# A change to a kernel

A Trainium2 kernel in Tile. Each change is traced through the code before it is run; then its result is given, and at the end why.

## The inputs

From the reference program:

~~~python
D_MODEL = 1024
BATCH = 1
SEQ = 512
DEPTH = 2
N_MIXERS = 2
CHUNK = 64
RMS_EPS = 1e-6
RWKV_HEAD = 64
RWKV_HEADS = D_MODEL // RWKV_HEAD
DECAY_LORA = max(32, int(round(1.8 * D_MODEL ** 0.5 / 32)) * 32)
A_LORA = max(32, int(round(1.8 * D_MODEL ** 0.5 / 32)) * 32)
GATE_LORA = max(32, int(round(0.6 * D_MODEL ** 0.8 / 32)) * 32)
GN_EPS = 64e-5
N_SHIFT_MIX = 6
SGU_BLOCK = 128
D_SGU = D_MODEL
SGU_GROUPS = 8
SGU_GROUP_DIM = D_SGU // SGU_GROUPS
LN_EPS = 1e-5
D_FF = -(-8 * D_MODEL // (3 * 256)) * 256
N_A = (DEPTH + 1) // N_MIXERS + (0 if N_MIXERS == 2 else 0)
N_B = DEPTH // N_MIXERS
kernel_name = "rwkv7_sgu_interleaved_sandwich_trunk"
_drawn_inputs = setup_inputs
def setup_inputs(seed: int = 0) -> dict:
    key = jax.random.key(seed)
    ks = jax.random.split(key, 32)
    D = D_MODEL
    nrm = lambda k, shape, scale: jax.random.normal(k, shape, jnp.float32) * scale
    return {
        "x": nrm(ks[0], (BATCH, SEQ, D), 1.0),
        "norm_gains": 1.0 + nrm(ks[1], (DEPTH, 4, D), 0.1),
        "rwkv_mix": jax.random.uniform(ks[2], (N_A, N_SHIFT_MIX, D), jnp.float32),
        "rwkv_w_rkv": nrm(ks[3], (N_A, 3, D, D), D ** -0.5),
        "rwkv_w0": jax.random.uniform(ks[4], (N_A, D), jnp.float32, -6.5, -1.5),
        "rwkv_w1": nrm(ks[5], (N_A, D, DECAY_LORA), D ** -0.5),
        "rwkv_w2": nrm(ks[6], (N_A, DECAY_LORA, D), 0.5 * DECAY_LORA ** -0.5),
        "rwkv_a0": nrm(ks[7], (N_A, D), 0.1),
        "rwkv_a1": nrm(ks[8], (N_A, D, A_LORA), D ** -0.5),
        "rwkv_a2": nrm(ks[9], (N_A, A_LORA, D), 0.5 * A_LORA ** -0.5),
        "rwkv_g1": nrm(ks[10], (N_A, D, GATE_LORA), D ** -0.5),
        "rwkv_g2": nrm(ks[11], (N_A, GATE_LORA, D), GATE_LORA ** -0.5),
        "rwkv_k_k": 0.85 + nrm(ks[12], (N_A, D), 0.05),
        "rwkv_k_a": 1.0 + nrm(ks[13], (N_A, D), 0.05),
        "rwkv_r_k": -0.04 + nrm(ks[14], (N_A, RWKV_HEADS, RWKV_HEAD), 0.02),
        "rwkv_gn_w": 1.0 + nrm(ks[15], (N_A, D), 0.1),
        "rwkv_gn_b": nrm(ks[16], (N_A, D), 0.02),
        "rwkv_w_o": nrm(ks[17], (N_A, D, D), D ** -0.5),
        "sgu_w_in": nrm(ks[18], (N_B, D, 2 * D_SGU), D ** -0.5),
        "sgu_b_in": nrm(ks[19], (N_B, 2 * D_SGU), 0.02),
        "sgu_ln_w": 1.0 + nrm(ks[20], (N_B, D_SGU), 0.1),
        "sgu_ln_b": nrm(ks[21], (N_B, D_SGU), 0.02),
        "sgu_ws": nrm(ks[22], (N_B, SGU_GROUPS, SGU_BLOCK, SGU_BLOCK), SGU_BLOCK ** -0.5),
        "sgu_bs": 1.0 + nrm(ks[23], (N_B, SGU_GROUPS, SGU_BLOCK), 0.1),
        "sgu_w_out": nrm(ks[24], (N_B, D_SGU, D), D_SGU ** -0.5),
        "ffn_w_gate": nrm(ks[25], (DEPTH, D, D_FF), D ** -0.5),
        "ffn_w_up": nrm(ks[26], (DEPTH, D, D_FF), D ** -0.5),
        "ffn_w_down": nrm(ks[27], (DEPTH, D_FF, D), D_FF ** -0.5),
    }
def setup_inputs(seed=0):
    import zlib
    import numpy as np
    out = dict(_drawn_inputs(seed))
    spreads = {}
    factors = {'rwkv_w1': 3.001,
     'rwkv_w2': 2.974,
     'rwkv_gn_b': 2.967,
     'sgu_b_in': 4.129,
     'sgu_ln_b': 7.808}
    for name, (base, spread) in spreads.items():
        noise = np.random.default_rng([zlib.crc32(name.encode()), seed]).standard_normal(out[name].shape)
        drawn = base * np.exp(spread * noise) if base else spread * noise
        out[name] = __import__('jax').numpy.asarray(drawn.astype(out[name].dtype))
    for name, factor in factors.items():
        out[name] = (out[name] * factor).astype(out[name].dtype)
    return out
~~~

## The kernel

This version passes the check below. Parts that the changes do not touch are left out, as marked.

~~~python
from contextlib import ExitStack
import concourse.bass as bass
import concourse.tile as tile
from concourse import mybir
from concourse.masks import make_identity
F32 = mybir.dt.float32
F32R = mybir.dt.float32r
I32 = mybir.dt.int32
AF = mybir.ActivationFunctionType
ALU = mybir.AluOpType
P = 128
T = 512
D = 1024
KT = D // P
TT = T // P
H2 = 8
C = 64
NC = T // C
DFF = 2816
NJ = DFF // P
RMS_EPS = 1e-6
# ... lines 22 to 30 stand in the diff
    def __init__(self, ctx, tc, ins, out):
        self.ctx, self.tc, self.nc = ctx, tc, tc.nc
        self.i = ins
        self.out = out
        nc = tc.nc
        ep = ctx.enter_context
        self.const = ep(tc.tile_pool(name="const", bufs=1))
        self.wp = ep(tc.tile_pool(name="wp", bufs=2))
        self.xp = ep(tc.tile_pool(name="xp", bufs=TT))
        self.f0p = ep(tc.tile_pool(name="f0p", bufs=2))
        self.gp = ep(tc.tile_pool(name="gp", bufs=2))
        self.sm = ep(tc.tile_pool(name="sm", bufs=4))
        self.sp = ep(tc.tile_pool(name="sp", bufs=1))
        self.wx, self.nw = None, 0
        self.side = nc.vector
        self.ps = ep(tc.tile_pool(name="ps", bufs=1, space=bass.MemoryType.PSUM))
        self.tags, self.turn = BANKS_RWKV, {}
        self.ident = self.const.tile([P, P], F32, name="ident")
        make_identity(nc, self.ident)
    def bank(self, tag, name):
        use = self.tags[tag]
        n = self.turn.get(use, 0)
        self.turn[use] = n + 1
        return self.ps.tile([P, 512], F32, name=name, tag=f"b{use[n % len(use)]}", bufs=1)
    def pa(self, name="pa"):
        return self.bank("pa", name)
    def pb(self, name="pb"):
        return self.bank("pb", name)
    def accs(self, half):
        return [self.bank("h1" if half else "h0", "acc") for _ in range(TT)]
    def slot(self, shape, dt, name, tag="s"):
        if tag == "x":
            return self.sx.tile(shape, dt, name=name, tag="x", bufs=XSLOTS)
        return self.sp.tile(shape, dt, name=name, tag="s", bufs=SLOTS)
    def split(self, hi, lo, src):
        self.nc.scalar.copy(hi, src)
        self.nc.vector.tensor_tensor(lo, src, hi.bitcast(F32), op=ALU.subtract)
    def weight(self, src, pool=False):
        nc = self.nc
        shape = [P] + list(src.shape[1:])
        raw = self.wp.tile(shape, F32, name="wraw", tag="wraw", bufs=2)
        nc.sync.dma_start(out=raw, in_=src)
        self.nw += 1
        wp = self.wx if self.wx and self.nw % 2 else self.wp
        hi = wp.tile(shape, F32R, name="whi", tag="whi", bufs=2)
        lo = wp.tile(shape, F32R, name="wlo", tag="wlo", bufs=2)
        if pool:
            nc.scalar.copy(hi, raw)
            nc.gpsimd.tensor_tensor(lo, raw, hi.bitcast(F32), op=ALU.subtract)
        else:
            self.split(hi, lo, raw)
        return hi, lo
    def mm3(self, out, lhs, rhs, start, stop):
        mm = self.nc.tensor.matmul
        mm(out, lhs[0], rhs[0], start=start, stop=False)
        mm(out, lhs[0], rhs[1], start=False, stop=False)
        mm(out, lhs[1], rhs[0], start=False, stop=stop)
    def rsqrt(self, ss, n, scale, eps):
        nc, sm = self.nc, self.sm
# ... lines 90 to 97 left out
        for _ in range(3):
# ... lines 99 to 102 left out
    def bcast_row(self, row):
        t = self.gp.tile([P, D], F32, name="gain", tag="gain", bufs=2)
        self.nc.gpsimd.dma_start(out=t, in_=row.partition_broadcast(P))
        return t
    def small(self, name):
        return self.sm.tile([P, 1], F32, name=name, tag=name, bufs=6 if name in ("rc", "rh") else 4)
# ... lines 109 to 128 left out
    def rows_T(self, xt, sums, bank):
# ... lines 130 to 133 left out
        for q in range(2):
            pt = bank("ptr")
# ... lines 136 to 140 left out
    def prenorm(self, col):
        hT = []
        def step(tt, xt, sums):
# ... lines 144 to 146 left out
            for kt, src in self.rows_T(xt, sums, lambda n: self.bank("tr", n)):
                g = self.vec[col][:, kt:kt + 1]
                hi, lo = hT[kt][:, 0, tok], hT[kt][:, 1, tok]
# ... lines 150 to 153 left out
        for tt in range(TT):
            junk = self.sm.tile([P, D], F32, name="hn", tag="hn", bufs=2)
            step(tt, xts[tt], [self.sumsq(xts[tt][:, c:c + 512], junk[:, c:c + 512]) for c in (0, 512)])
    def out_proj(self, acts, wrows, nk, row, xts, store=None, tail=6, step=None):
        nc = self.nc
        v = nc.vector
        gain = self.bcast_row(row)
        f0, part = [], []
        nu = nk // 2
        for half in range(2):
            cols = slice(half * 512, half * 512 + 512)
            acc = self.accs(half)
            def mms(k, tt, w):
                tok = slice(tt * P, (tt + 1) * P)
                hi, lo = acts(k)
                self.mm3(acc[tt], (hi[:, tok], lo[:, tok]), w, k == 0, k == nk - 1)
            def unit(u):
                hi, lo = self.weight(wrows(u)[:, :, cols])
                return [(hi[:, j, :], lo[:, j, :]) for j in range(2)]
            late = tail // 2 if half else 0
# ... lines 174 to 183 left out
            for tt in range(TT):
                hn = self.sm.tile([P, D], F32, name="hn", tag="hn", bufs=2)
                lo, hi = hn[:, 0:512], hn[:, 512:1024]
# ... lines 187 to 189 left out
                        ft = self.f0p.tile([P, 2, 512], F32, name="f0", tag="f0", bufs=2)
# ... lines 191 to 233 left out
    def load_features(self):
# ... lines 235 to 240 left out
        for li in range(2):
            for n in (0, 2):
                names.append((f"g{li}{n}", i["norm_gains"][li, n].rearrange("(k p) -> k p", p=P), KT))
        rows = self.sm.tile([P, D], F32, name="frows", tag="hn", bufs=2)[:, 0:P]
        self.vec, at = {}, 0
        vecT = self.const.tile([P, P], F32, name="vecT")
        for n, src, cnt in names:
            nc.sync.dma_start(out=rows[at:at + cnt, :], in_=src)
            self.vec[n] = vecT[:, at:at + cnt]
            at += cnt
        pt = self.pa("vt")
        nc.tensor.transpose(pt[:, 0:P], rows, self.ident)
        nc.vector.tensor_copy(vecT, pt[:, 0:P])
    def rwkv(self, nxt):
        nc, i, tc = self.nc, self.i, self.tc
        v, a, g = nc.vector, nc.scalar, nc.gpsimd
        mm = nc.tensor.matmul
        with ExitStack() as ctx:
            ep = ctx.enter_context
# ... lines 260 to 280 stand in the diff
            g.memset(mk2, 1.0)
            for r in (0, 64):
                for j, op in ((0, ALU.is_gt), (1, ALU.is_ge)):
                    g.affine_select(out=mk2[r:r + 64, j, :], in_=mk2[r:r + 64, j, :], compare_op=op,
                                    fill=0.0, base=0, pattern=[[1, C]], channel_multiplier=-1)
            rmask = rp.tile([P, NC, C], mybir.dt.bfloat16, name="rmask")
            g.memset(rmask, 1.0)
            g.memset(rmask[:, :, 0:1], 0.0)
            bones = rp.tile([P, P], F32, name="bones")
# ... lines 290 to 292 left out
            halfb = rp.tile([P, 2, KT], F32, name="halfb")
            v.tensor_scalar(halfb[:, 0, :], self.vec["rwkv_w0"], 0.5, None, op0=ALU.mult)
            v.tensor_scalar(halfb[:, 1, :], self.vec["rwkv_a0"], -0.5, None, op0=ALU.mult)
            hka = rp.tile([P, 2, KT], F32, name="hka")
# ... lines 297 to 302 left out
            hsel = rp.tile([P, 2], F32, name="hsel")
# ... lines 304 to 322 left out
            def to_h(tt, xt, sums):
                for kt, src in self.rows_T(xt, sums, lambda n: self.bank("pl", n)):
                    dst = h[kt // 2][:, kt % 2, 1 + tt * P:1 + (tt + 1) * P]
# ... lines 326 to 335 left out
            v.tensor_scalar(omix, self.vec["mix"], -1.0, 1.0, op0=ALU.mult, op1=ALU.add)
            mixv = lambda c, kt: self.vec["mix"][:, c * KT + kt:c * KT + kt + 1]
            omixv = lambda c, kt: omix[:, c * KT + kt:c * KT + kt + 1]
            def mixed(c, kt):
                t = e("xs")
                a.activation(t, hk(kt), AF.Copy, scale=omixv(c, kt))
                v.scalar_tensor_tensor(t, hs(kt), mixv(c, kt), t, op0=ALU.mult, op1=ALU.add)
                return t
            def mixed_split(c, nx):
                r = []
                for kt in range(KT):
                    t = mixed(c, kt)
                    if kt < nx:
                        s = xslot("xsx", [P, 2, T], F32R)
                    else:
                        s = s4("xsp", [P, 2, T], F32R)
                    self.split(s[:, 0, :], s[:, 1, :], t)
# ... lines 353 to 358 stand in the diff
                v.tensor_tensor(t, w1, mv.broadcast_to([P, KT, 2, 64]), op=ALU.mult)
            acc = self.bank("pt", "lora")
            for j, src in enumerate((hk, hs)):
                for kt in range(KT):
                    mm(acc, w1m[j][:, kt].rearrange("p j n -> p (j n)"), src(kt), start=j == 0 and kt == 0,
                       stop=j == 1 and kt == KT - 1)
            hf = el("hf")
            a.activation(hf[0:64], acc[0:64], AF.Tanh)
            v.tensor_copy(hf[64:128], acc[64:128])
            hid = rp.tile([P, 2, T], F32R, name="hid")
# ... lines 369 to 383 stand in the diff
                g1h, g1l = self.weight(i["rwkv_g1"][0].rearrange("(kt p) n -> p kt n", p=P)[:, :, 0:P])
                g1b = e2("g1b", (P, KT, 32))
                nc.sync.dma_start(out=g1b, in_=i["rwkv_g1"][0].rearrange("(kt p) n -> p kt n", p=P)[:, :, P:160])
                g1s = e2("g1s", (P, KT, 64), F32R)
                self.split(g1s[:, :, 0:32], g1s[:, :, 32:64], g1b)
                accA, accB = self.pb("gA"), self.pb("gB")
                for kt in range(KT):
                    xg = mixed(5, kt)
                    xgs = s4("xgs", [P, 2, T], F32R)
                    self.split(xgs[:, 0, :], xgs[:, 1, :], xg)
                    self.mm3(accA, (g1h[:, kt, :], g1l[:, kt, :]), (xgs[:, 0, :], xgs[:, 1, :]), kt == 0, kt == KT - 1)
                    if kt:
                        mm(accB[0:32], g1s[:, kt, 0:32], xgs[:, 1, :], start=False, stop=False)
                    mm(accB[0:64], g1s[:, kt, :], xgs[:, 0, :], start=kt == 0, stop=kt == KT - 1)
                    if kt == 0:
                        mm(accB[0:32], g1s[:, kt, 0:32], xgs[:, 1, :], start=False, stop=False)
                sgf = e("sgf")
                a.activation(sgf, accA, AF.Tanh, scale=0.5)
                v.tensor_scalar(sgf, sgf, 0.5, 0.5, op0=ALU.mult, op1=ALU.add)
                self.split(sg[:, 0, :], sg[:, 1, :], sgf)
                sb = e("sgbf")
                a.copy(sb[0:32], accB[32:64])
                v.tensor_tensor(sb[0:32], sb[0:32], accB[0:32], op=ALU.add)
                a.activation(sb[0:32], sb[0:32], AF.Tanh, scale=0.5)
                v.tensor_scalar(sb[0:32], sb[0:32], 0.5, 0.5, op0=ALU.mult, op1=ALU.add)
# ... lines 409 to 416 stand in the diff
                        hi, lo = self.weight(wrkv[2].rearrange("(u j p) n -> u p j n", p=P, j=4)[u][:, :, cols])
                        for j in range(4):
                            kt = 4 * u + j
                            for tt in range(TT):
                                tok = slice(tt * P, (tt + 1) * P)
                                self.mm3(acc[tt // 2][:, (tt % 2) * 256:(tt % 2) * 256 + 256],
                                         (xs[kt][:, 0, tok], xs[kt][:, 1, tok]), (hi[:, j, :], lo[:, j, :]),
                                         kt == 0 and tt % 2 == 0, kt == KT - 1 and tt % 2 == 1)
                    for n in range(2):
                        t = e("vev")
                        a.copy(t, acc[n])
                        nc.sync.dma_start(out=Vd.rearrange("(n j p) f -> n p j f", p=P, j=2)[n][:, :, cols],
                                          in_=t.rearrange("p (j f) -> p j f", j=2))
            fv = lambda n, p: self.vec[n][:, p:p + 1]
            def small_split(name, src_fn, b):
                raw = rp.tile([P, 2 * P], F32, name=name, tag="ss_raw", bufs=1)
                src_fn(raw, slice(b * 2 * P, (b + 1) * 2 * P))
                hi = rp.tile([P, 2 * P], F32R, name=name + "h", tag="ss_hi", bufs=2)
                lo = rp.tile([P, 2 * P], F32R, name=name + "l", tag="ss_lo", bufs=2)
                self.split(hi, lo, raw)
                return hi, lo
            def load_wa2(raw, cs):
                nc.sync.dma_start(out=raw[0:64], in_=i["rwkv_w2"][0][:, cs])
# ... lines 440 to 466 stand in the diff
                Ppf = Pp.rearrange("p q c t -> p (q c) t")
                g.memset(Ppf[:, :, 0:1], 1.0)
                a.activation(Ppf[:, :, 1:C + 1], flat(cum).rearrange("p (c t) -> p c t", t=C), AF.Exp, scale=-DECAY)
# ... lines 470 to 476 stand in the diff
                g.tensor_tensor(flat(kp), flat(kp), flat(k), op=ALU.mult)
# ... lines 478 to 484 stand in the diff
                a.activation(flat(ri), flat(ri), AF.Exp, scale=-0.5)
# ... lines 486 to 556 stand in the diff
                g.tensor_tensor(LAs, LAs, m16.unsqueeze(1).unsqueeze(3).broadcast_to([P, 16, 4, 16]), op=ALU.mult)
                LXd, Dmd = diag(LX), diag(Dm)
                for j in range(15):
                    n = 15 - j
                    tm = rp.tile([P, 2, 64], F32, name="tm", tag="tm", bufs=1)
                    tv = tm[:, :, 0:n * (j + 1)].rearrange("p b (i c) -> p b i c", c=j + 1)
# ... lines 563 to 579 stand in the diff
                quarters = [(64 * hd + 32 * x, hd, x) for hd in q2 for x in q2]
                Qp = self.bank("pt", "Qp")
                for u in range(16):
                    for z, hd, x in quarters:
                        mm(Qp[z:z + 32, u * 32:(u + 1) * 32], LAu[z:z + 32, u, 32 * x:32 * x + 32], Dn[z:z + 32, u, x, :],
                           start=True, stop=True)
                Qs = el("Qs", (P, 16, 32))
                v.tensor_tensor(Qs, Qp.rearrange("p (u s) -> p u s", s=32), id32.unsqueeze(1).broadcast_to([P, 16, 32]), op=ALU.add)
                Np = self.bank("pt", "Np")
                Tp = self.bank("pt", "Tp")
                for u in range(16):
                    for z, hd, x in quarters:
                        if x == 0:
                            mm(Np[z:z + 32, u * 32:(u + 1) * 32], Dt[z:z + 32, u, x, :], Qs[z:z + 32, u, :], start=True, stop=True)
# ... lines 594 to 602 left out
                Q2p = self.bank("pt", "Q2p")
                for u in range(16):
                    for z in (0, 64):
                        mm(Q2p[z + 32:z + 64, u * 32:(u + 1) * 32], LAu[z:z + 32, u, 32:64], Dn2[z:z + 32, u, :],
                           start=True, stop=True)
                Q2 = el("Q2", (P, 16, 32))
                a.copy(Q2[32:64].rearrange("p u s -> p (u s)"), Q2p[32:64, :])
                v.tensor_copy(Q2[96:128].rearrange("p u s -> p (u s)"), Q2p[96:128, :])
                T2p = self.bank("pt", "T2p")
                for u in range(16):
                    for hd in q2:
                        z = 64 * hd
                        mm(T2p[z:z + 32, u * 32:(u + 1) * 32], Q2[z + 32:z + 64, u, :], bdT[z + 32:z + 64, u, hd, 32:64],
                           start=True, stop=True)
                for hd, cp in ((0, a.copy), (1, v.tensor_copy)):
# ... lines 618 to 624 stand in the diff
                    a.copy(mt.rearrange("p c f -> p (c f)"), mp)
                    for hd in range(2):
                        rows, other = head[hd], head[1 - hd]
                        gh = self.bank("pt", "gh")
# ... lines 629 to 641 stand in the diff
                    for hd in range(2):
                        nc.sync.dma_start(out=su[64 * (1 - hd):64 * (1 - hd) + 64, :, hd, :], in_=vv[:, :, hd, :])
                        if c == 0:
                            g.memset(su[64 * hd:64 * hd + 64, :, hd, :], 0.0)
                    return su
                su = new_su(0)
                for c in range(NC):
                    hh, cc = c // 4, c % 4
# ... lines 650 to 672 stand in the diff
                        su = nsu
                return Y
            def group_norm(b, o, Y, tts):
                n, n4 = len(tts), 4 * len(tts)
                ts = slice(tts[0], tts[-1] + 1)
                last = b == 3
                m = v if last else g
                fs = slice(b * 2 * P, (b + 1) * 2 * P)
                y4 = Y[:, ts].rearrange("p t q (h v) -> p (t q h) v", h=2)
                yf = Y[:, ts].rearrange("p t q f -> p t (q f)")
                mu = self.sm.tile([P, n4], F32, name="mu", tag="mu", bufs=2)
                v.tensor_reduce(mu, y4, axis=mybir.AxisListType.X, op=ALU.add)
                v.tensor_scalar(mu, mu, 1.0 / 64, None, op0=ALU.mult)
                v.tensor_tensor(y4, y4, mu.unsqueeze(2).broadcast_to([P, n4, C]), op=ALU.subtract)
                sq = self.sm.tile([P, n4, C], F32, name="hn", tag="hn", bufs=2)
# ... lines 688 to 695 left out
                for q in range(2):
                    g.tensor_tensor(Vn[:, :, q], Vn[:, :, q],
                                    o["BN"][:, ts, q].unsqueeze(3).broadcast_to([P, n, 2, C]), op=ALU.mult)
                gw = self.gnw[:, fs].unsqueeze(1).broadcast_to([P, n, 2 * P])
                gb = self.gnb[:, fs].unsqueeze(1).broadcast_to([P, n, 2 * P])
                vf = Vn.rearrange("p t q h v -> p t (q h v)")
                g.tensor_tensor(vf, vf, gb, op=ALU.add)
                m.tensor_tensor(yf, yf, gw, op=ALU.mult)
                v.tensor_tensor(yf, yf, vf, op=ALU.add)
            def finish(b, o, Y):
                for tts in ((0, 1), (2, 3)) if b == 3 else ((0, 1, 2, 3),):
                    group_norm(b, o, Y, tts)
                fs = slice(b * 2 * P, (b + 1) * 2 * P)
                gh, gl = small_split("g2", load_g2, b)
                raw = rp.tile([96, 2 * P], F32, name="g2r", tag="ss_raw", bufs=1)
                for r in (0, 32, 64):
                    nc.sync.dma_start(out=raw[r:r + 32], in_=i["rwkv_g2"][0][P:160, fs])
# ... lines 713 to 763 stand in the diff
                nc.sync.dma_start(out=xts[t], in_=i["x"][0, t * P:(t + 1) * P, :])
            wo = i["rwkv_w_o"][0].rearrange("(u j p) n -> u p j n", p=P, j=2)
            hT, step = self.prenorm("g02") if nxt else (None, None)
            self.out_proj(acts, lambda u: wo[u], KT, i["norm_gains"][0, 1], xts, tail=4, step=step)
            return xts, hT
    def sgu(self, xts, hT, step):
        nc, i = self.nc, self.i
        v, a, g = nc.vector, nc.scalar, nc.gpsimd
        mm = nc.tensor.matmul
# ... lines 773 to 777 left out
        for q in range(2):
            pt = self.pa("wst")
# ... lines 780 to 785 left out
        for half in range(2):
            cols = slice(D + half * 512, D + half * 512 + 512)
            hc = slice(half * 512, half * 512 + 512)
            acc = self.accs(half)
            for u in range(4):
                hi, lo = self.weight(w_in.rearrange("(u j p) n -> u p j n", p=P, j=2)[u][:, :, cols], pool=half == 0)
# ... lines 792 to 803 left out
        for tt in range(TT):
# ... lines 805 to 814 left out
        for m in range(KT):
            hi, lo = self.weight(w_in.rearrange("(kt p) n -> p kt n", p=P)[:, :, m * P:(m + 1) * P])
            acc = self.pa("u")
# ... lines 818 to 822 left out
        for m in range(8):
            acc = self.pa("s")
# ... lines 825 to 835 left out
def build(tc, ins, out, only=None):
    with ExitStack() as ctx:
# ... lines 838 to 847 left out
        if only != "rwkv":
            k.tags = BANKS
            k.fp = ctx.enter_context(tc.tile_pool(name="fp", bufs=1))
            k.wx = ctx.enter_context(tc.tile_pool(name="wx", bufs=2))
# ... lines 852 to 891 left out
~~~

## The check

Each version is built for the chip and then run in the instruction-level simulator with its race detector on. The run must end, and the outputs must be finite and agree with the reference within bounds. A version can fail by a data race, a semaphore race, a deadlock, NaN or inf, wrong values, a read of memory that it has not written, or a refusal by the build. The simulator fills memory that was never written with NaN and refuses most reads of bytes that still belong to an earlier tile. Tile gives a tile its slot at its first write; tiles of one tag take their slots in the order in which the code first writes them, while other ready work may be reordered; a deadlock over slots is found when the kernel is built. The race detector takes semaphore waits and drains, with what follows from them, as order. Queue order serves between TensorE's matmuls and transposes, except in the row-tile case below; on another engine it does not order a compute instruction's write after an earlier compute instruction's read, whatever the distance. It also counts as data races, when nothing orders them, two engines on one PSUM bank and 32-partition quadrant, reads included; two matmuls from different row tiles of one tiling mode into one bank and quadrant; and two Pool instructions in which different Q7 cores both read or both write the same 16 partitions, the cores being counted from each operand's start partition. A wait on an engine's compute instruction covers its earlier compute instructions. Most reads of SBUF or PSUM bytes last written under another tensor's name are refused, padding included.

## Change 1, to the kernel above

~~~diff
--- before.py
+++ after.py
@@ -22,9 +22,12 @@
 GN_EPS = 64e-5
 LN_EPS = 1e-5
 LN_HALF = -0.6931471805599453
-BANKS_RWKV = dict(pa=(0,), pl=(1, 2), pt=(3, 4), pb=(5, 6), pf=(7,), h0=(0, 1, 2, 3), h1=(4, 7, 5, 6), tr=(1, 2))
+BANKS_RWKV = dict(pa=(0,), pl=(1, 2), pt=(3, 4), pb=(5, 6), pe=(0, 7, 3, 4), us=(0,), yp=(7,), mp=(5,), pf=(6,),
+                  h0=(0, 1, 2, 3), h1=(4, 7, 5, 6), tr=(1, 2))
 BANKS = dict(pa=(3, 0, 4, 7), pb=(1, 2, 5, 6), h0=(1, 2, 5, 6), h1=(3, 0, 4, 7), tr=(1, 2, 5, 6))
 SLOTS = 17
+E2 = 7
+PLAN = "P0 P1 E0 P2 E1 P3 E2 E3 X0 F0 V0 V1 F1 B0 V2 V3 S0 F2 B1 N0 S1 F3 B2 N1 S2 B3 N2 S3 N3".split()
 XSLOTS = 13
 DECAY = 0.5 * 0.6065306597126334
 class Trunk:
@@ -260,21 +263,19 @@
             rp = ep(tc.tile_pool(name="rp", bufs=1))
             dp = ep(tc.tile_pool(name="dp", bufs=1, space=bass.MemoryType.DRAM))
             Vd = dp.tile([T, D], F32, name="Vd")
-            kd = dp.tile([KT, P, T], F32, name="kd")
-            rd = dp.tile([KT, P, T], F32, name="rd")
+            sa = [dp.tile([2, P, 2, T], F32, name="sa") for _ in range(4)]
+            sb = [dp.tile([P, 2, NC, 2, C], F32, name="sb") for _ in range(4)]
             od = dp.tile([KT, P, T], F32, name="od")
             def e(name, shape=(P, T), dt=F32):
                 return rp.tile(list(shape), dt, name=name, tag="e", bufs=2)
             def el(name, shape=(P, T), dt=F32):
                 return rp.tile(list(shape), dt, name=name, tag="el", bufs=2)
             def e2(name, shape=(P, 2, T), dt=F32):
-                return rp.tile(list(shape), dt, name=name, tag="e2", bufs=7)
+                return rp.tile(list(shape), dt, name=name, tag="e2", bufs=E2)
             def s4(name, shape, dt=F32):
                 return self.slot(shape, dt, name)
             def xslot(name, shape, dt=F32):
                 return self.xp.tile(shape, dt, name=name, tag="x", bufs=TT)
-            def wslot(name, shape, tag):
-                return self.wp.tile(shape, F32, name=name, tag=tag, bufs=2)
             def gslot(name, shape):
                 return self.gp.tile(shape, F32, name=name, tag="gain", bufs=2)
             mk2 = rp.tile([P, 2, C], F32, name="mk2")
@@ -353,6 +354,9 @@
                     r.append(s)
                 return r
             wrkv = i["rwkv_w_rkv"][0]
+            q2 = range(2)
+            units = [(hh, q) for hh in range(2) for q in q2]
+            head = [slice(0, 64), slice(64, 128)]
             w1m = [s4("w1m", [P, KT, 2, 64]) for _ in range(2)]
             for t, m in ((w1m[0], omix), (w1m[1], self.vec["mix"])):
                 mv = m[:, 3 * KT:5 * KT].rearrange("p (j k) -> p k j", j=2).unsqueeze(3)
@@ -369,15 +373,18 @@
             self.split(hid[:, 0, :], hid[:, 1, :], hf)
             def feat_proj(w, xs, p):
                 acc = self.bank("pl", "proj")
-                hi, lo = self.weight(w.rearrange("(kt p) n -> p kt n", p=P)[:, :, p * P:(p + 1) * P], pool=p % 2 == 1)
+                hi, lo = self.weight(w.rearrange("(kt p) n -> p kt n", p=P)[:, :, p * P:(p + 1) * P], pool=True)
                 for kt in range(KT):
                     self.mm3(acc, (hi[:, kt, :], lo[:, kt, :]), (xs[kt][:, 0, :], xs[kt][:, 1, :]), kt == 0, kt == KT - 1)
                 return acc
-            def kr_proj(w, xs, dst, ps):
-                for p in ps:
-                    t = e("ev")
-                    a.copy(t, feat_proj(w, xs, p))
-                    nc.sync.dma_start(out=dst[p], in_=t)
+            def kr_proj(b):
+                o = []
+                for w, xs, n in ((wrkv[1], xk, "k"), (wrkv[0], xr, "r")):
+                    t = e2(n)
+                    for q in q2:
+                        a.copy(t[:, q, :], feat_proj(w, xs, 2 * b + q))
+                    o.append(t)
+                return o
             sg = rp.tile([P, 2, T], F32R, name="sg")
             sgb = rp.tile([96, T], F32R, name="sgb")
             def g_hidden():
@@ -409,8 +416,8 @@
                 a.copy(sgb[0:32], sb[0:32])
                 a.copy(sgb[32:64], sb[0:32])
                 v.tensor_tensor(sgb[64:96], sb[0:32], sgb[0:32].bitcast(F32), op=ALU.subtract)
-            def v_proj(xs):
-                for qt in range(4):
+            def v_proj(xs, qts):
+                for qt in qts:
                     cols = slice(qt * 256, qt * 256 + 256)
                     acc = [self.pb("v") for _ in range(2)]
                     for u in range(2):
@@ -440,27 +447,25 @@
                 nc.sync.dma_start(out=raw[64:128], in_=i["rwkv_a2"][0][:, cs])
             def load_g2(raw, cs):
                 nc.sync.dma_start(out=raw, in_=i["rwkv_g2"][0][0:P, cs])
-            q2 = range(2)
             flat = lambda t: t.rearrange("p q t -> p (q t)")
-            def early(b):
+            full = lambda t: t.rearrange("p b r -> p (b r)")[:, 0:1024].rearrange("p (t s) -> p t s", s=32)
+            diag = lambda t: t[:, :, 0:512].rearrange("p b (t s) -> p b t s", s=32)
+            def early(b, k, r):
                 wh, wl = small_split("wa2", load_wa2, b)
-                pc = self.sm.tile([P, 2, NC], F32, name="pc", tag="pc", bufs=3)
+                pc = rp.tile([P, 2, NC], F32, name="pc", tag="pc", bufs=4)
                 pr = lambda q: 2 * b + q
                 fcs = lambda q: slice(q * P, (q + 1) * P)
-                k, r = e2("k"), e2("r")
-                nc.sync.dma_start(out=k, in_=kd[2 * b:2 * b + 2].rearrange("q p t -> p q t"))
-                nc.sync.dma_start(out=r, in_=rd[2 * b:2 * b + 2].rearrange("q p t -> p q t"))
-                tw, ta = e2("tw"), e2("ta")
+                tw, ta = (self.f0p.tile([P, 2, T], F32, name=n, tag="f0", bufs=2) for n in ("tw", "ta"))
                 for q in q2:
-                    acc = self.pa("w")
+                    acc = self.bank("pe", "w")
                     self.mm3(acc, (wh[0:64, fcs(q)], wl[0:64, fcs(q)]), (hid[0:64, 0, :], hid[0:64, 1, :]), True, True)
                     a.activation(tw[:, q, :], acc, AF.Tanh, scale=0.5, bias=halfb[:, 0, pr(q):pr(q) + 1])
                 for q in q2:
-                    acc = self.pa("a")
+                    acc = self.bank("pe", "a")
                     self.mm3(acc, (wh[64:128, fcs(q)], wl[64:128, fcs(q)]), (hid[64:128, 0, :], hid[64:128, 1, :]), True, True)
                     a.activation(ta[:, q, :], acc, AF.Tanh, scale=-0.5, bias=halfb[:, 1, pr(q):pr(q) + 1])
                 v.tensor_scalar(flat(tw), flat(tw), 1.0, None, op0=ALU.add)
-                cum = e2("cum")
+                cum = gslot("cum", [P, 2, T])
                 for q in q2:
                     v.tensor_tensor_scan(cum[:, q], rmask.rearrange("p c t -> p (c t)"), tw[:, q], 0.0, op0=ALU.mult, op1=ALU.add)
                 Pp = e2("Pp", (P, 2, NC, C + 1))
@@ -470,7 +475,7 @@
                 Pi = cum
                 a.activation(flat(Pi), flat(cum), AF.Exp, scale=DECAY, bias=lnh[:, 0:1])
                 v.tensor_copy(pc, Pp[:, :, :, C])
-                kp = e2("kp")
+                kp = gslot("kp", [P, 2, T])
                 for q in q2:
                     v.tensor_scalar(kp[:, q, :], ta[:, q, :], hka[:, 0, pr(q):pr(q) + 1], hka[:, 1, pr(q):pr(q) + 1],
                                     op0=ALU.mult, op1=ALU.add)
@@ -478,7 +483,7 @@
                 ri = tw
                 for q in q2:
                     a.activation(ri[:, q, :], k[:, q, :], AF.Square, scale=fv("rwkv_k_k", pr(q)))
-                    ssp = self.pa("ssp")
+                    ssp = self.bank("pe", "ssp")
                     mm(ssp, bones, ri[:, q, :], start=True, stop=True)
                     v.tensor_scalar(ri[:, q, :], ssp, 1e-24, None, op0=ALU.max)
                 a.activation(flat(ri), flat(ri), AF.Ln)
@@ -486,71 +491,73 @@
                 kk = k
                 for q in q2:
                     v.scalar_tensor_tensor(kk[:, q, :], k[:, q, :], nkk[:, pr(q):pr(q) + 1], ri[:, q, :], op0=ALU.mult, op1=ALU.mult)
-                return dict(k=kk, r=r, ta=ta, kp=kp, Pp=Pp, Pi=Pi, pc=pc)
-            def late(b, o):
-                kk, r, ta, kp, Pp, Pi, pc = (o[n] for n in ("k", "r", "ta", "kp", "Pp", "Pi", "pc"))
-                pr = lambda q: 2 * b + q
-                LA = gslot("LA", [P, 2, NC, C]) if b == 0 else wslot("LA", [P, 2, NC, C], "wlo")
+                sv = lambda t: flat(t).rearrange("p (c t) -> p c t", t=C)
+                ma = ri
+                v.tensor_tensor(sv(ma), sv(kk), Ppf[:, :, 0:C], op=ALU.mult)
+                v.scalar_tensor_tensor(flat(kk), flat(ta), -1.0, flat(kk), op0=ALU.add, op1=ALU.mult)
+                v.tensor_tensor(flat(kk), flat(kk), flat(Pi), op=ALU.mult)
+                bps = self.bank("pe", "bps")
+                for q in q2:
+                    v.scalar_tensor_tensor(ta[:, q, :], r[:, q, :], fv("rwkv_r_k", pr(q)), kp[:, q, :], op0=ALU.mult, op1=ALU.mult)
+                    for c in range(NC):
+                        tt, par = c // 2, c % 2
+                        mm(bps[par * 64:par * 64 + 64, (tt * 2 + q) * 2:(tt * 2 + q) * 2 + 2], ta[:, q, c * C:(c + 1) * C],
+                           hsel, start=True, stop=True)
+                BN = rp.tile([P, TT, 2, 2], F32, name="bn", tag="bn", bufs=4)
+                v.tensor_copy(BN.rearrange("p t q h -> p (t q h)"), bps[:, 0:16])
+                g.tensor_tensor(sv(r), sv(r), Ppf[:, :, 1:C + 1], op=ALU.mult)
+                g.tensor_tensor(flat(kp), flat(kp), flat(Pi), op=ALU.mult)
+                nc.sync.dma_start(out=sa[b][0], in_=ma)
+                nc.sync.dma_start(out=sa[b][1], in_=r)
+                for hd in range(2):
+                    for n, t in ((hd, kk), (1 - hd, kp)):
+                        nc.sync.dma_start(out=sb[b][head[hd], :, :, n, :].rearrange("p q c t -> p (q c) t"), in_=sv(t)[head[hd]])
+                return dict(pc=pc, BN=BN)
+            def front(b, o):
+                pc = o["pc"]
+                MV, ST, BX = {}, {}, {}
+                for hh in range(2):
+                    st = ST[hh] = e2("ST", (P, 2, 4, 2, C))
+                    nc.sync.dma_start(out=st.rearrange("p q c n t -> p q (c n t)"),
+                                      in_=sb[b][:, :, 4 * hh:4 * hh + 4].rearrange("p q c n t -> p q (c n t)"))
+                    for q in q2:
+                        mv = MV[hh, q] = s4("MV", [P, 2, 4, 2, C])
+                        for hd in range(2):
+                            for n in range(2):
+                                nc.sync.dma_start(out=mv[head[hd], n, :, hd],
+                                                  in_=sa[b][n, head[hd], q, 4 * hh * C:4 * hh * C + 4 * C].rearrange("p (c t) -> p c t", t=C))
+                LA = e2("LA", (P, 2, NC, C))
                 LX = self.f0p.tile([P, 2, 528], F32, name="LX", tag="f0", bufs=2)
                 Dm = self.f0p.tile([P, 2, 528], F32, name="Dm", tag="f0", bufs=2)
-                full = lambda t: t.rearrange("p b r -> p (b r)")[:, 0:1024].rearrange("p (t s) -> p t s", s=32)
-                diag = lambda t: t[:, :, 0:512].rearrange("p b (t s) -> p b t s", s=32)
                 for hd in range(2):
                     g.memset(LA[64 * hd + 32:64 * hd + 64, :, :, 0:32], 0.0)
                 g.memset(full(Dm), 0.0)
                 g.memset(Dm.rearrange("p b r -> p (b r)")[:, 0:1024:33], 1.0)
-                units = [(hh, q) for hh in range(2) for q in q2]
-                head = [slice(0, 64), slice(64, 128)]
-                ch = lambda t, rows, hh, q: t[rows, q].rearrange("p (c t) -> p c t", t=C)[:, 4 * hh:4 * hh + 4]
-                MV, ST, BX = {}, {}, {}
                 for hh, q in units:
-                    mv = MV[hh, q] = s4("MV", [P, 4, 2, 2, C])
-                    cs = slice(4 * hh, 4 * hh + 4)
-                    for hd in range(2):
-                        rows = head[hd]
-                        v.tensor_tensor(mv[rows, :, 0, hd, :], ch(kk, rows, hh, q), Pp[rows, q, cs, 0:C], op=ALU.mult)
-                        g.tensor_tensor(mv[rows, :, 1, hd, :], ch(r, rows, hh, q), Pp[rows, q, cs, 1:C + 1], op=ALU.mult)
-                v.scalar_tensor_tensor(flat(kk), flat(ta), -1.0, flat(kk), op0=ALU.add, op1=ALU.mult)
-                for hh in range(2):
-                    stt = s4("ST", [P, 2, 4, 2, C]) if b == 0 else wslot("ST", [P, 2, 4, 2, C], "whi")
-                    for q in q2:
-                        st = ST[hh, q] = stt[:, q]
-                        for hd in range(2):
-                            rows = head[hd]
-                            v.tensor_tensor(st[rows, :, hd, :], ch(kk, rows, hh, q), ch(Pi, rows, hh, q), op=ALU.mult)
-                            g.tensor_tensor(st[rows, :, 1 - hd, :], ch(kp, rows, hh, q), ch(Pi, rows, hh, q), op=ALU.mult)
-                bps = self.pa("bps")
-                for q in q2:
-                    v.scalar_tensor_tensor(r[:, q, :], r[:, q, :], fv("rwkv_r_k", pr(q)), kp[:, q, :], op0=ALU.mult, op1=ALU.mult)
-                    for c in range(NC):
-                        tt, par = c // 2, c % 2
-                        mm(bps[par * 64:par * 64 + 64, (tt * 2 + q) * 2:(tt * 2 + q) * 2 + 2], r[:, q, c * C:(c + 1) * C],
-                           hsel, start=True, stop=True)
-                BN = self.sm.tile([P, TT, 2, 2], F32, name="bn", tag="bn", bufs=3)
-                v.tensor_copy(BN.rearrange("p t q h -> p (t q h)"), bps[:, 0:16])
-                for hh, q in units:
-                    st, mv = ST[hh, q], MV[hh, q]
-                    bx = BX[hh, q] = (xslot if b == 0 and hh == 0 else s4)("BX", [P, 4, 3, C])
+                    st, mv = ST[hh][:, q], MV[hh, q]
+                    bx = BX[hh, q] = s4("BX", [P, 4, 3, C])
                     for hd in range(2):
                         rows, other = head[hd], head[1 - hd]
                         lm = self.bank("pl", "lm")
                         for cc in range(4):
-                            mm(lm[:, cc * P:(cc + 1) * P], st[rows, cc].rearrange("p a t -> p (a t)"), mv[rows, cc, :, hd, :],
-                               start=True, stop=True)
+                            mm(lm[:, cc * P:(cc + 1) * P], st[rows, cc].rearrange("p n t -> p (n t)"), mv[rows, :, cc, hd, :], start=True, stop=True)
                         lv = lm.rearrange("p (c a t) -> p c a t", c=4, a=2)
                         la = LA[:, q, 4 * hh:4 * hh + 4]
-                        v.tensor_tensor(mv[other, :, :, hd, :], lv[other], mk2[other].unsqueeze(1).broadcast_to([64, 4, 2, C]),
-                                        op=ALU.mult)
+                        v.tensor_tensor(mv[other, :, :, hd].rearrange("p a c t -> p c a t"), lv[other],
+                                        mk2[other].unsqueeze(1).broadcast_to([64, 4, 2, C]), op=ALU.mult)
                         for z, x in ((64 * hd, 0), (64 * hd + 32, 32)):
                             a.copy(la[z:z + 32, :, x:C], lv[z:z + 32, :, 0, x:C])
                         a.copy(bx[rows, :, 1, :], lv[rows, :, 1, :])
                     g.tensor_tensor(bx[:, :, 1, :], bx[:, :, 1, :], mk2[:, 1:2, :].broadcast_to([P, 4, C]), op=ALU.mult)
-                    sf = st.rearrange("p c a t -> p c (a t)")
+                    sf = st.rearrange("p c n t -> p c (n t)")
                     g.tensor_tensor(sf, sf, pc[:, q, 4 * hh:4 * hh + 4].unsqueeze(2).broadcast_to([P, 4, 2 * C]), op=ALU.mult)
                     pt = self.bank("pl", "bkt")
                     for cc in range(4):
                         nc.tensor.transpose(pt[:, cc * P:(cc + 1) * P], sf[:, cc], self.ident)
                     a.copy(bx[:, :, 0:3:2, :], pt.rearrange("p (c h f) -> p c h f", c=4, h=2))
+                o.update(MV=MV, BX=BX, LA=LA, LX=LX, Dm=Dm)
+            def back(b, o):
+                MV, BX, LA, LX, Dm = (o[n] for n in ("MV", "BX", "LA", "LX", "Dm"))
                 v.transpose(full(LX), LA.rearrange("p q c (x t) -> p t (q c x)", x=2))
                 LAu = LA.rearrange("p q c t -> p (q c) t")
                 LAs = LA.rearrange("p q c (x t) -> p (q c) x t", t=16)
@@ -563,17 +570,17 @@
                     v.tensor_tensor(tv, LXd[:, :, j + 1:16, j:j + 1].broadcast_to([P, 2, n, j + 1]),
                                     Dmd[:, :, j:j + 1, 0:j + 1].broadcast_to([P, 2, n, j + 1]), op=ALU.mult)
                     v.tensor_tensor(Dmd[:, :, j + 1:16, 0:j + 1], Dmd[:, :, j + 1:16, 0:j + 1], tv, op=ALU.add)
-                Dt = (gslot if b == 0 else xslot)("Dt", [P, 16, 2, 32])
+                Dt = e2("Dt", (P, 16, 2, 32))
                 Dn = self.sm.tile([P, 16, 2, 32], F32, name="hn", tag="hn", bufs=2)
                 v.transpose(Dn.rearrange("p u x s -> p s (u x)"), full(Dm).rearrange("p t s -> p s t"))
                 v.transpose(Dt.rearrange("p u x t -> p t (u x)"), full(Dm))
                 MVt = {}
                 for hh in range(2):
-                    mt = xslot("MVt", [P, 2, 4, P]) if b == 0 else wslot("MVt", [P, 2, 4, P], "wraw")
+                    mt = e2("MVt", (P, 2, 4, P))
                     for q in q2:
                         pt = self.bank("pl", "mvt")
                         for cc in range(4):
-                            nc.tensor.transpose(pt[:, cc * P:(cc + 1) * P], MV[hh, q][:, cc, 0].rearrange("p h t -> p (h t)"),
+                            nc.tensor.transpose(pt[:, cc * P:(cc + 1) * P], MV[hh, q][:, 0, cc].rearrange("p h t -> p (h t)"),
                                                 self.ident)
                         MVt[hh, q] = mt[:, q]
                         a.copy(mt[:, q].rearrange("p c f -> p (c f)"), pt)
@@ -618,7 +625,7 @@
                     z = 64 * hd
                     cp(bdT[z:z + 32, :, hd, 32:64], T2p[z:z + 32, :].rearrange("p (u t) -> p u t", t=32))
                 for hh, q in units:
-                    mp, mt, mv, bx = self.bank("pt", "mp"), MVt[hh, q], MV[hh, q], BX[hh, q]
+                    mp, mt, mv, bx = self.bank("mp" if b else "pt", "mp"), MVt[hh, q], MV[hh, q], BX[hh, q]
                     for cc in range(4):
                         mm(mp[:, cc * P:(cc + 1) * P], bdT[:, q * NC + 4 * hh + cc].rearrange("p h t -> p (h t)"), mt[:, cc, :],
                            start=True, stop=True)
@@ -629,13 +636,12 @@
                         for cc in range(4):
                             mm(gh[:, cc * P:(cc + 1) * P], mt[rows, cc, :], bx[rows, cc, hd:hd + 2, :], start=True, stop=True)
                         gv = gh.rearrange("p (c a t) -> p c a t", c=4, a=2)
-                        a.copy(mv[rows, :, 0, hd, :], gv[rows, :, hd])
-                        v.tensor_tensor(mv[other, :, 0, hd, :], gv[other, :, hd], bx[other, :, 2 * hd, :], op=ALU.add)
-                        v.tensor_tensor(mv[:, :, 1, hd, :], gv[:, :, 1 - hd], mv[:, :, 1, hd, :], op=ALU.add)
-                return dict(MV=MV, pc=pc, BN=BN)
+                        a.copy(mv[rows, 0, :, hd], gv[rows, :, hd])
+                        v.tensor_tensor(mv[other, 0, :, hd], gv[other, :, hd], bx[other, :, 2 * hd, :], op=ALU.add)
+                        v.tensor_tensor(mv[:, 1, :, hd], gv[:, :, 1 - hd], mv[:, 1, :, hd], op=ALU.add)
             def scan(b, o):
                 MV, pc = o["MV"], o["pc"]
-                Y = (s4 if b == 0 else xslot)("Y", [P, TT, 2, P])
+                Y = xslot("Y", [P, TT, 2, P])
                 def new_su(c):
                     su = rp.tile([P, 2, 2, C], F32, name="su", tag="su", bufs=5)
                     vv = Vd[c * C:(c + 1) * C, 2 * b * P:2 * b * P + 2 * P].rearrange("t (q h v) -> t q h v", q=2, h=2)
@@ -650,23 +656,23 @@
                     tt, par = c // 2, c % 2
                     if c < NC - 1:
                         nsu = new_su(c + 1)
-                        us = self.pb("us")
+                        us = self.bank("us", "us")
                         for q in q2:
                             for hd in range(2):
                                 rows = slice(64 * hd, 64 * hd + 64)
-                                mm(us[rows, q * C:(q + 1) * C], MV[hh, q][:, cc, 0, hd, :], su[:, q, hd, :], start=True, stop=True)
+                                mm(us[rows, q * C:(q + 1) * C], MV[hh, q][:, 0, cc, hd, :], su[:, q, hd, :], start=True, stop=True)
                         for q in q2:
                             for hd in range(2):
                                 rows = slice(64 * hd, 64 * hd + 64)
                                 v.scalar_tensor_tensor(nsu[rows, q, hd, :], su[rows, q, hd, :], pc[rows, q, c:c + 1],
                                                        us[rows, q * C:(q + 1) * C], op0=ALU.mult, op1=ALU.add)
                     if par == 0:
-                        yp = self.pb("Yp")
+                        yp = self.bank("yp", "Yp")
                     yr = slice(64 * par, 64 * par + 64)
                     for q in q2:
                         for hd in range(2):
                             yc = slice(q * P + hd * C, q * P + hd * C + C)
-                            mm(yp[yr, yc], MV[hh, q][:, cc, 1, hd, :], su[:, q, hd, :], start=True, stop=True)
+                            mm(yp[yr, yc], MV[hh, q][:, 1, cc, hd, :], su[:, q, hd, :], start=True, stop=True)
                     if par == 1:
                         a.copy(Y[:, tt].rearrange("p q f -> p (q f)"), yp[:, 0:2 * P])
                     if c < NC - 1:
@@ -713,51 +719,56 @@
                 gx = rp.tile([96, 2 * P], F32R, name="g2x", tag="g2x", bufs=1)
                 a.copy(gx, raw)
                 v.tensor_tensor(gx[32:64], raw[32:64], gx[32:64].bitcast(F32), op=ALU.subtract)
-                ob = e2("ob")
+                obs = []
                 for q in range(2):
                     fc = slice(q * P, (q + 1) * P)
                     gps = self.bank("pf", "gate")
                     self.mm3(gps, (gh[:, fc], gl[:, fc]), (sg[:, 0, :], sg[:, 1, :]), True, False)
                     mm(gps, gx[:, fc], sgb, start=False, stop=True)
-                    gT = e("gT")
-                    a.copy(gT, gps)
+                    ob = e("ob")
+                    obs.append(ob)
+                    a.copy(ob, gps)
                     yt = self.bank("pf", "yt")
                     for tt in range(TT):
                         nc.tensor.transpose(yt[:, tt * P:(tt + 1) * P], Y[:, tt, q, :], self.ident)
-                    v.tensor_tensor(ob[:, q, :], yt, gT, op=ALU.mult)
-                if b == 3:
-                    return ob
-                nc.sync.dma_start(out=od[2 * b:2 * b + 2].rearrange("q p t -> p q t"), in_=ob)
+                    v.tensor_tensor(ob, yt, ob, op=ALU.mult)
+                    if b < 3:
+                        nc.sync.dma_start(out=od[2 * b + q], in_=ob)
+                return obs
             g_hidden()
-            xs = mixed_split(1, 4)
-            kr_proj(wrkv[1], xs, kd, range(H2))
-            xs = mixed_split(0, 4)
-            kr_proj(wrkv[0], xs, rd, range(2))
-            ops = {0: early(0)}
-            kr_proj(wrkv[0], xs, rd, range(2, H2))
-            xs = mixed_split(2, 0)
-            ops[0].update(late(0, ops[0]))
-            ops[1] = early(1)
-            v_proj(xs)
-            self.gnw = self.bcast_row(i["rwkv_gn_w"][0])
-            self.gnb = self.bcast_row(i["rwkv_gn_b"][0])
-            for b in range(4):
-                Y = scan(b, ops[b])
-                if b < 3:
-                    ops[b + 1].update(late(b + 1, ops[b + 1]))
-                if b < 2:
-                    ops[b + 2] = early(b + 2)
-                OB = finish(b, ops[b], Y)
+            xk = mixed_split(1, 4)
+            xr, kr, ops, Y = None, {}, {}, {}
+            for n in PLAN:
+                f, b = n[0], int(n[1])
+                if f == "P":
+                    if xr is None:
+                        xr = mixed_split(0, 0)
+                    kr[b] = kr_proj(b)
+                elif f == "E":
+                    ops[b] = early(b, *kr[b])
+                elif f == "X":
+                    xs = mixed_split(2, 4)
+                    self.gnw = self.bcast_row(i["rwkv_gn_w"][0])
+                    self.gnb = self.bcast_row(i["rwkv_gn_b"][0])
+                elif f == "V":
+                    v_proj(xs, [b])
+                elif f == "F":
+                    front(b, ops[b])
+                elif f == "B":
+                    back(b, ops[b])
+                elif f == "S":
+                    Y[b] = scan(b, ops[b])
+                else:
+                    OB = finish(b, ops[b], Y[b])
             oT = {}
             def acts(k):
                 if k not in oT:
-                    if k >= 6:
-                        oT["raw"] = OB
-                    elif k % 2 == 0:
-                        oT["raw"] = s4("oraw", [P, 2, T])
-                        nc.sync.dma_start(out=oT["raw"], in_=od[k:k + 2].rearrange("q p t -> p q t"))
+                    if k < 6 and k % 2 == 0:
+                        oraw = s4("oraw", [P, 2, T])
+                        nc.sync.dma_start(out=oraw, in_=od[k:k + 2].rearrange("q p t -> p q t"))
+                        oT["raw"] = [oraw[:, 0, :], oraw[:, 1, :]]
                     oT[k] = s4("oT", [P, 2, T], F32R)
-                    self.split(oT[k][:, 0, :], oT[k][:, 1, :], oT["raw"][:, k % 2, :])
+                    self.split(oT[k][:, 0, :], oT[k][:, 1, :], OB[k - 6] if k >= 6 else oT["raw"][k % 2])
                 return oT[k][:, 0, :], oT[k][:, 1, :]
             xts = [self.xp.tile([P, D], F32, name="x", tag="x", bufs=TT) for _ in range(TT)]
             for t in range(TT):
~~~

### Trace

1. Hunks, in order.
- Constants: bank tags pe=(0,7,3,4), us=(0,), yp=(7,), mp=(5,) and pf=(6,) replace pf=(7,). `E2 = 7` and the `PLAN` string are new.
- DRAM: `kd` and `rd` go. `sa` (four tiles [2,P,2,T]) and `sb` (four tiles [P,2,NC,2,C]) arrive in pool `dp`, bufs=1. `wslot` is removed.
- `q2`, `units` and `head` move up. `feat_proj` always uses the Pool path for the weight residue. `kr_proj(b)` leaves k and r in two `e2` tiles.
- `v_proj` takes a list of quarters.
- `early`: tw/ta go to tag `f0` (bufs=2), cum/kp to `gain` (bufs=2), pc/bn to `rp` (bufs=4). It forms ma, kk and BN, then stores to `sa`/`sb`.
- `late` splits into `front` (ST, MV, LA, Dm, BX) and `back` (LX, Dt, Dn, MVt, solve). The MV layout becomes [P,2,4,2,C].
- `scan`: Y in tag `x`, banks us and yp. `finish`: ob in `e`, returning two tiles. The driver loops over `PLAN`; `acts` reads `OB[k - 6]`.

2. Banks. Does `us=(0,)` or `mp=(5,)` alias a bank under another tag? `bank` names the PSUM tag from the bank number, so two uses of bank 0 share a one-slot tag and Tile serializes them. us and Yp move from two rotating banks to one each. An even chunk's Yp stays open through the odd chunk, while us sits in bank 0, a different bank. No conflict arises here.

3. Names. `sb` now names the DRAM list in `rwkv`, and `g_hidden` has `sb = e("sgbf")`. The latter is local to that function, so `sb[b]` in `early` still reaches the list. `xk` and `xr` are bound before the first `kr_proj` call: `xr = mixed_split(0, 0)` runs at P0. These close.

4. Layout. `early` stores kk at n=hd and kp at n=1-hd in `sb`, rows `head[hd]`. The old ST held kk at index hd and kp at 1-hd on the same rows, so the ST load reproduces the old content. MV is loaded as `mv[head[hd], n, :, hd]`, with n=0 the ma product and n=1 the r product, as the old `mv[rows, :, 0/1, hd, :]` had. The other head's rows are filled from `lv[other]` before the transposes in `back`. Every MV byte has a writer before its first read there.

5. The in-place changes in `early`. `ma = ri` overwrites tw after kk consumed ri. `ta` is read in `flat(ta), -1.0`, then overwritten with the r·r_k·kp product; kp is multiplied by Pi only afterwards. bps therefore uses unscaled kp and unscaled r. The old code took that product after r's use in MV and before any scaling of kp itself. The values agree.

6. Tag `e2`, 7 slots. P0: k0, r0; P1: k1, r1; E0: Pp0; P2: k2, r2. That makes seven. E1's Pp1 takes a slot once E0 has used up k0, r0 or Pp0, which needs nothing later. Around F1 and B0: LA0, ST, ST, LA1, Dt0, MVt, MVt make exactly seven. This tag alone does not block.

7. Tag `s`, 17 slots. At F0, xs holds four (`mixed_split(2, 4)` puts the other four in `x`), and MV0 and BX0 hold eight. F1 adds four MV, giving 16, then the first BX gives 17. The next BX of F1 must wait for BX0 (released by `back(0)`) or xs (released by V3). Can `back(0)` proceed while F1 is half done? That depends on the tags it shares with F1, so `f0` comes next.

8. Tag `f0`, bufs=2. In `front`: `LX = self.f0p.tile(...)`, `Dm = self.f0p.tile(...)`. Only Dm is written there: `g.memset(full(Dm), 0.0)`. LX's first write is in `back`: `v.transpose(full(LX), LA.rearrange(...))`. The question is the order of first writes under PLAN `... F0 V0 V1 F1 B0 ...`.
- E0 to E3: tw, ta, four times over. Each pair is released when its `early` ends.
- F0: Dm0 takes one slot.
- F1: Dm1 takes the other slot. Its memset needs no data, so nothing holds it back.
- B0: LX0 needs a third slot.

9. Who could release a slot to LX0? Dm0's last readers are in `back(0)`: `v.transpose(Dn..., full(Dm)...)` and the Dt transpose. They follow the 15-trip loop, which reads `LXd[:, :, j + 1:16, j:j + 1]`, that is, LX0 itself. Dm1's last readers are in `back(1)`, whose loop reads LX1, and LX1 stands behind LX0 in the tag's first-write order. So LX0 waits on Dm0, and Dm0 waits on LX0.

10. Could the scheduler write LX0 before Dm1 and escape? Tiles of one tag are first written in code order. `front(1)` precedes `back(0)` in PLAN, so Dm1 comes first. Taking slots at the tile() call would have given LX0 and Dm0 the pair, but slots are given at first write. The old `late` wrote Dm, then LX, of one block before the next block's pair, so two slots sufficed. Lines 557 to 562 as printed do not write LX earlier, and the whole of `front` is visible.

11. `sa` and `sb`: `dp.tile(..., name="sa")` four times in a bufs=1 pool with no tag. If the default tag is shared among them, and if DRAM tiles wait for slots as the others do, sa[1]'s write at E1 would wait for F0's read of sa[0]. F0's ST stands behind Pp2 and Pp3 in `e2`, while tw1 holds an `f0` slot, so that would lock as well. How the default tag forms inside a list comprehension is not certain from the code, so this stays a second possibility of the same kind.

12. Remaining places. `ob` and `OB`: two `e` tiles, both kept from N3 into `acts`, with no other `e` tile in the printed lines after them. Y in `x` has four slots: Y0 follows xs, whose four `x` tiles are released by V3. Then the four xts wait for Y's releases by each `finish`. That closes. `kd`/`rd` have no remaining reader.

13. Weighing. The `f0` cycle holds on every schedule that keeps first-write order, and it is met when slots are assigned, before any value could be wrong or any race seen. The possible lock through `sa`/`sb` ends the same way. The layouts and in-place orders traced above hold. The forecast is a deadlock found at the build, with LX of block 0 waiting for a slot held by Dm of blocks 0 and 1.

Verdict before the run: it deadlocks (chance of passing: 5 in 100).

### Result

The version deadlocked.

~~~text
DeadlockException: Deadlock detected!
Tile su_2706 (needed by I-2707, InstDMACopy from kernel.py::649) is waiting for a slot of tag 'su' (without tag= or offset=, a tile's tag is its name) of pool 'rp' (bufs=5); all of that tag's slots are held by su_2633, su_2638, su_2655, su_2672, su_2689.
Tile g2_4702 (needed by I-4703, InstDMACopy from kernel.py::449) is waiting for a slot of tag 'ss_raw' of pool 'rp' (bufs=1); all of that tag's slots are held by g2r_4097.
Tile g2x_4101 (needed by I-4102, InstTensorCopy from kernel.py::720) is waiting for a slot of tag 'g2x' (without tag= or offset=, a tile's tag is its name) of pool 'rp' (bufs=1); all of that tag's slots are held by g2x_3351.
Tile LX_1507 (needed by I-1992, InstStreamTranspose from kernel.py::561) is waiting for a slot of tag 'f0' of pool 'f0p' (bufs=2); all of that tag's slots are held by Dm_1508, Dm_1879.
Tile gain_4984 (needed by I-4985, InstDMACopy from kernel.py::108) is waiting for a slot of tag 'gain' (without tag= or offset=, a tile's tag is its name) of pool 'gp' (bufs=2); all of that tag's slots are held by gain_1478, gain_1480.
Tile mvt_2057 (needed by I-2058, InstMatmult from kernel.py::583) is waiting for a slot of tag 'b1' of pool 'ps' (bufs=1); all of that tag's slots are held by mvt_2044.
Tile mvt_2063 (needed by I-2064, InstMatmult from kernel.py::583) is waiting for a slot of tag 'b2' of pool 'ps' (bufs=1); all of that tag's slots are held by mvt_2050.
Tile whi_5068 (needed by I-5070, InstTensorCopy from kernel.py::69) is waiting for a slot of tag 'whi' (without tag= or offset=, a tile's tag is its name) of pool 'wp' (bufs=2); all of that tag's slots are held by whi_4992, whi_5030.
Tile MV_2769 (needed by I-2770, InstDMACopy from kernel.py::527) is waiting for a slot of tag 's' of pool 'sp' (bufs=17); all of that tag's slots are held by BX_1513, BX_1540, BX_1567, BX_1594, BX_1884, BX_1911, BX_1938, BX_1965, MV_1484, MV_1489, MV_1496, MV_1501, MV_1855, MV_1860, MV_1867, MV_1872, MV_2764.
[cut]
~~~

## Trying a fix

Steps 8 and 9 found it: `LX_1507`, on the `f0` line of the message, waits in `back(0)` for one of 2 slots held by `Dm_1508` and `Dm_1879`. Dm needs no slot before `back`, so moving its creation and memsets there pairs it with LX block by block.

~~~diff
--- before.py
+++ after.py
@@ -528,10 +528,6 @@
                                                   in_=sa[b][n, head[hd], q, 4 * hh * C:4 * hh * C + 4 * C].rearrange("p (c t) -> p c t", t=C))
                 LA = e2("LA", (P, 2, NC, C))
-                LX = self.f0p.tile([P, 2, 528], F32, name="LX", tag="f0", bufs=2)
-                Dm = self.f0p.tile([P, 2, 528], F32, name="Dm", tag="f0", bufs=2)
                 for hd in range(2):
                     g.memset(LA[64 * hd + 32:64 * hd + 64, :, :, 0:32], 0.0)
-                g.memset(full(Dm), 0.0)
-                g.memset(Dm.rearrange("p b r -> p (b r)")[:, 0:1024:33], 1.0)
                 for hh, q in units:
                     st, mv = ST[hh][:, q], MV[hh, q]
@@ -556,7 +552,11 @@
                         nc.tensor.transpose(pt[:, cc * P:(cc + 1) * P], sf[:, cc], self.ident)
                     a.copy(bx[:, :, 0:3:2, :], pt.rearrange("p (c h f) -> p c h f", c=4, h=2))
-                o.update(MV=MV, BX=BX, LA=LA, LX=LX, Dm=Dm)
+                o.update(MV=MV, BX=BX, LA=LA)
             def back(b, o):
-                MV, BX, LA, LX, Dm = (o[n] for n in ("MV", "BX", "LA", "LX", "Dm"))
+                MV, BX, LA = (o[n] for n in ("MV", "BX", "LA"))
+                LX = self.f0p.tile([P, 2, 528], F32, name="LX", tag="f0", bufs=2)
+                Dm = self.f0p.tile([P, 2, 528], F32, name="Dm", tag="f0", bufs=2)
+                g.memset(full(Dm), 0.0)
+                g.memset(Dm.rearrange("p b r -> p (b r)")[:, 0:1024:33], 1.0)
                 v.transpose(full(LX), LA.rearrange("p q c (x t) -> p t (q c x)", x=2))
                 LAu = LA.rearrange("p q c t -> p (q c) t")
~~~

Each `back` now takes both `f0` slots and frees them before the next block's pair, so LX0 depends on no later tile. The patch adds no memory. In the printed code, `s` and `e2` drain through V3, each `back` and each `scan`. `Dm_1879` holding a slot means all four `early` calls had freed theirs, which speaks against a lock through `sa`. A hidden race or a lock through left-out lines remains possible; passing is likelier. Chance of passing: 72 in 100.

The patched version passed the check.

The run confirms that no deadlock, race or wrong value remains under the check; the patched version was not run on a chip. The patch cures the fault for the check and keeps the `front`/`back` split. It gives up one overlap: the Dm memsets of the next block can no longer run ahead in `front`, since they now wait for the previous `back` to free a slot of `f0`.

## Why change 1 failed

The deciding rule is the builder's, as stated with the check: a slot is given at the first write, and first writes within a tag keep code order. The loop in `back` reads both LX and Dm, so neither tile of a block's pair can be released before both are written. With two slots, both must therefore have their first write before the first write of the next block's pair. The old `late` kept that order, because Dm and LX of one block were written and used up inside one call. The split put the two first writes into different calls, with the next block's `front` between them.

On a chip. The build stops while the instructions are being ordered, so no program exists and nothing reaches a chip.

The trace in hindsight. Steps 8 to 10 decided it; the message names the same waiter and the same two holders.

Step 11 is false in "so that would lock as well": the patched version keeps the `sa` and `sb` lists unchanged and passes. Its chain also joins the wrong loads: ST is loaded from `sb`, while `sa[0]` is read by the MV loads, whose tag is `s`, so ST's place in `e2` does not hold that read back. In the failing build, four BX tiles of block 1 (BX_1884 to BX_1965) already held slots, so block 1's loads had been scheduled. Step 13's "The possible lock through `sa`/`sb` ends the same way" falls with it. The message says that a tile's tag is its name; how the four DRAM tiles of each list avoid a lock is not shown. Step 11 rested on a guess.

Step 7's doubt is settled: the `s` holders are 8 BX, 8 MV and MV_2764, 17 in all, so xs had been released.

To carry over. When a fused block is split so that two blocks are in flight, list each shared tag's first writes in the new order, and check that, whenever all slots of a tag are held, at least one holder can be released without a later first write of that tag, directly or through another tag.
